# A change to a kernel

A Trainium2 kernel in raw Bass. Each change is traced through the code before it is run; then its result is given, and at the end why.

## The inputs

From the reference program:

~~~python
D_MODEL = 1024
BATCH = 1
SEQ = 256
DEPTH = 2
N_META = 16
GRID_W = 64
GLA_HEADS = 4
GLA_DK = 64
GLA_DV = 128
GLA_KEY = GLA_HEADS * GLA_DK
GLA_VAL = GLA_HEADS * GLA_DV
GLA_RANK = 16
GLA_TAU = 16.0
CHUNK = 64
ATT_HEADS = 8
ATT_KV_HEADS = 2
HEAD_DIM = 64
ATT_Q = ATT_HEADS * HEAD_DIM
ATT_KV = ATT_KV_HEADS * HEAD_DIM
Q_BLOCK = 128
ROPE_THETA = 10000.0
D_FF = 2816
EPS = 1e-6
IN_SIZES = (GLA_KEY, GLA_KEY, GLA_VAL, GLA_VAL, GLA_RANK, GLA_RANK,
            ATT_Q, ATT_KV, ATT_KV, D_MODEL, D_MODEL)
D_IN = sum(IN_SIZES)
SPLIT_POINTS = tuple(int(s) for s in np.cumsum(IN_SIZES)[:-1])
N_MIXERS = 2
N_CONV_LAYERS = (DEPTH + N_MIXERS - 1) // N_MIXERS
N_ATTN_LAYERS = DEPTH // N_MIXERS
CONV_WIDTH = 3
N_HEADS = 16
KV_LATENT = 128
N_IDX_HEADS = 8
IDX_DIM = 64
TOPK_MAX = 256
ATTN_IN_WIDTH = N_HEADS * KV_LATENT + KV_LATENT + N_IDX_HEADS * IDX_DIM + IDX_DIM + N_IDX_HEADS
N_BUCKETS = 32
MAX_DISTANCE = 128
N_GROUPS = 8
EXPERTS_PER_GROUP = 8
LN_EPS = 1e-5
def setup_inputs(seed=0):
    out = dict(first_inputs(seed))
    for name, value in second_inputs(seed + 1).items():
        if name != "x":
            out[name + "_2"] = value
    return out
def setup_inputs(seed=0):
    import zlib
    import numpy as np
    out = dict(_drawn_inputs(seed))
    spreads = {}
    factors = {'gla_gn': 3.408,
     'q_norm': 8.0,
     'k_norm': 8.0,
     'b_merge': 7.234,
     'kv_norm_g_2': 8.0,
     'kidx_ln_g_2': 6.977,
     'kidx_ln_b_2': 8.0,
     'router_bg_2': 8.0,
     'router_be_2': 8.0}
    for name, (base, spread) in spreads.items():
        noise = np.random.default_rng([zlib.crc32(name.encode()), seed]).standard_normal(out[name].shape)
        drawn = base * np.exp(spread * noise) if base else spread * noise
        out[name] = __import__('jax').numpy.asarray(drawn.astype(out[name].dtype))
    for name, factor in factors.items():
        out[name] = (out[name] * factor).astype(out[name].dtype)
    return out
~~~

## The kernel

This version passes the check below. Parts that the changes do not touch are left out, as marked.

~~~python
from contextlib import ExitStack
import numpy as np
import concourse.bass as bass
from concourse import mybir
ALU = mybir.AluOpType
ACT = mybir.ActivationFunctionType
AX = mybir.AxisListType
F32 = mybir.dt.float32
F32R = mybir.dt.float32r
I32 = mybir.dt.int32
P = 128
D = 1024
KD = D // P
SEQ, META = 256, 16
# ... lines 15 to 35 left out
HIGHS, CHUNK = 3, 1408
class Layout:
    def __init__(self):
        self.at, self.n = {}, 0
    def add(self, name, n):
        self.at[name] = (self.n, n)
        self.n += n
    def __call__(self, buf, name, rows=P):
        a, n = self.at[name]
        return buf[0:rows, a:a + n]
def const_layout():
    c = Layout()
    for name, n in (("mean_d", 128), ("eps_rms", 1), ("eps_ln", 1), ("ident", 128), ("ones", 128), ("mean128", 128),
                    ("mean64", 128), ("swap", 128), ("before", 128), ("sum4", 32), ("low", 64), ("high", 64),
# ... lines 50 to 54 left out
def small_layout():
    s = Layout()
    for name, n in (("gains", 48), ("final", 8), ("gla_b", 8), ("gla_gn", 8), ("qn", 2), ("kn", 2),
                    ("bmerge", 32), ("convk", 24), ("kvg", 1), ("kig", 1), ("kib", 1), ("rb", 144),
                    ("ln1g", 16), ("ln1b", 16), ("ln2g", 16), ("ln2b", 16), ("rel", COPIES * NH2), ("gla_w", 512)):
        s.add(name, n)
    return s
def constants():
    c = const_layout()
    out = np.zeros((P, c.n), np.float32)
    def put(name, v):
        a, n = c.at[name]
# ... lines 67 to 81 left out
    put("before", p[:, None] < p[None])
# ... lines 83 to 124 left out
class Steps:
    def __init__(self, eng, own):
        self.eng, self.own, self.sent, self.seen, self.last = eng, own, {}, {}, None
    def done(self, ins, sem=None):
        sem = sem or self.own
        self.sent[sem] = self.sent.get(sem, 0) + 1
        ins.then_inc(sem, 1)
        self.last = (sem, self.sent[sem])
    def settle(self):
        self.eng.wait_ge(*self.last)
    def need(self, sem, k=1):
        self.seen[sem] = self.seen.get(sem, 0) + k
        self.eng.wait_ge(sem, self.seen[sem])
def weight_plan(w):
# ... lines 139 to 142 left out
    def cols(label, src, ranges):
        def view(buf):
            n = sum(b - a for a, b in ranges)
            v = buf[:, 0:KD * n].rearrange("p (k n) -> p k n", k=KD)
            at, out = 0, []
            for a, b in ranges:
                out.append((v[:, :, at:at + b - a], rows(src, a, b)))
                at += b - a
# ... lines 151 to 252 left out
GATE_BANKS, WOVEN_BANK = (5, 6), 7
# ... lines 254 to 257 left out
def build_model(nc, w, cst_dram, small_dram, h0_dram, table_dram, out_dram):
    CL, SL = const_layout(), small_layout()
    with ExitStack() as ctx:
# ... lines 261 to 270 left out
        def sem(name):
            return ctx.enter_context(nc.semaphore(name))
        CST, SM = sb("CST", [P, CL.n]), sb("SM", [P, SL.n])
        H = sb("H", [P, KD, T])
        XN = sb("XN", [P, KD, T], twin=True)
        SQ = sb("SQ", [P, KD, T], twin=True)
        RS = sb("RS", [P, T])
        RW = sb("RW", [P, KD, 72])
        IDS = sb("IDS", [1, MORE + 1], I32)
        RING_B = [sb(f"wring{i}", [P, SLOT], twin=True) for i in range(RING)]
        RING_B.append(sb("wring3", [P, HIGHS * CHUNK], twin=True))
        ARENA = sb("ARENA", [P, ARENA_N], twin=True)
        bank = [ctx.enter_context(nc.psum_tensor(f"bank{i}", [P, 512], F32)) for i in range(8)]
        X2, R2 = H[:, :, 0:SEQ], XN[:, :, 0:SEQ]
        def const(name, rows=P):
            return CL(CST, name, rows)
        def small(name, rows=P):
            return SL(SM, name, rows)
        class Arena:
            def __init__(self, start=0):
                self.n = start
            def __call__(self, *shape):
                n = int(np.prod(shape))
                v = ARENA[:, self.n:self.n + n]
                self.n += n
                assert self.n <= ARENA_N, self.n
                names = "abcd"[:len(shape)]
                kw = {names[i]: shape[i] for i in range(1, len(shape))}
                return v.rearrange(f"p ({' '.join(names)}) -> p {' '.join(names)}", **kw) if kw else v
        bank_full = {e: [sem(f"bank{b}_full_{e}") for b in range(8)] for e in ("act", "dve")}
        bank_free = {e: [sem(f"bank{b}_free_{e}") for b in range(8)] for e in ("act", "dve")}
        act_step, dve_step = sem("act_step"), sem("dve_step")
        w_ready = [sem(f"w_ready{i}") for i in range(RING)]
        half_used = sem("half_sum_done")
# ... lines 305 to 311 stand in the diff
        rw_ready = sem("router_weights_ready")
        h_tile = sem("h_tile")
        sum_tile = sem("sum_tile")
        x_tile = sem("x_tile")
        sq_ready = sem("sq_ready")
        std_ready = sem("std_ready")
        xn_ready = sem("xn_ready")
        gate_scaled, silu_ready = sem("gate_scaled"), sem("silu_ready")
        hid_ready = sem("hid_ready")
        a2d, a2p = sem("act_result_for_dve"), sem("act_result_for_pe")
        d2a, d2p = sem("dve_result_for_act"), sem("dve_result_for_pe")
        rows_done = sem("products_from_other_rows_done")
        pv_done = sem("values_product_done")
        gla_ready = sem("decayed_keys_ready")
        heads_ready = sem("scaled_heads_ready")
        y_sum, y_high, y_ready = sem("merged_sum_ready"), sem("merged_high_ready"), sem("merged_ready")
        tbl_w, tbl_r = sem("bias_table_written"), sem("bias_table_read")
        ids_ready = sem("ids_ready")
        M = []
        for l in range(2):
            M.append(MoeSignals(
                w13=[sem(f"moe{l}_w13_ready{i}") for i in range(GROUP)],
                w2=[sem(f"moe{l}_w2_ready{i}") for i in range(GROUP)],
                **{k: sem(f"moe{l}_{name}") for k, name in (
                    ("sel", "select_ready"), ("g_full", "gather_full"), ("xg", "gathered"), ("up", "up_full"),
                    ("hs", "up_copied"), ("t", "turned"), ("sg", "silu_ready"), ("ht", "hidden_ready"),
                    ("y", "down_full"), ("ys", "down_copied"), ("put", "put_ready"), ("added", "added"),
                    ("ps", "put_step"), ("ss", "select_step"))}))
        stored = sem("stored")
        plan = weight_plan(w)
        where, count, owner, n = {}, [0] * RING, [None] * RING, 0
        for label, view in plan:
# ... lines 344 to 353 left out
        def chunk_views(c):
            label, k, n, view = chunks[c]
            at = c % HIGHS * CHUNK
            high = RING_B[RING][:, at:at + k * n].rearrange("p (k n) -> p k n", k=k)
# ... lines 358 to 413 left out
        def _(pe):
# ... lines 415 to 419 left out
            def products(b, reader, freer, groups):
                claim(b)
                for g in groups:
                    if g is None:
                        st.done(ins, rows_done)
                        st.settle()
# ... lines 426 to 443 left out
            def used(label):
                last_use[label] = st.last
            progress = {"chunk": 0}
            def split_sum(o, tiles, start=True, stop=True, before=None, cols=slice(0, P), again=False):
# ... lines 448 to 452 left out
                for k, (xh, xl) in enumerate(tiles):
                    if before:
                        before(k)
# ... lines 456 to 460 left out
            def chunk_done(ins, s):
                st.done(ins, s)
                chunk_use[progress["chunk"] - 1] = st.last
                last_use[chunks[progress["chunk"] - 1][0]] = st.last
# ... lines 465 to 485 left out
            def layer_norm(b):
                claim(b)
                for k in range(KD):
                    st.need(sum_tile)
                    ins = nc.tensor.matmul(bank[b][:, 0:SEQ], const("mean_d"), R2[:, k, :], start=(k == 0),
                                           stop=(k == KD - 1))
                st.done(ins, bank_full["dve"][b])
                held[b] = "dve"
                column_means(b + 1, "mean_d", rows(SQ, SEQ), "act")
            def ffn(l, j):
                n = SEQ if (l, j) == (1, 1) else T
                tiles = pairs(SQ, XN, KD, n)
                for f in range(NF):
# ... lines 499 to 501 left out
                    ins = split_sum(bank[pair][:, 0:n], tiles, before=(lambda k: st.need(xn_ready)) if f == 0 else None)
# ... lines 503 to 512 left out
                for c in range(4):
                    for h in range(2):
                        for dt in range(2):
# ... lines 516 to 518 left out
                            ins = split_sum(bank[b][:, 0:n], tiles[h * 11:h * 11 + 11], start=(h == 0), stop=(h == 1),
                                            before=(lambda f: st.need(hid_ready)) if (c, dt) == (0, 0) else None)
# ... lines 521 to 543 left out
            def mixer(l):
# ... lines 545 to 564 left out
                for i in range(4):
                    d, tile = i // 2, i % 2
                    products(4 + i, "dve", "dve",
                             [[(bank[4 + i][:, 0:T],
                                small("gla_w")[32 * d:32 * d + 16, l * 256 + tile * P:l * 256 + tile * P + P],
# ... lines 570 to 626 left out
                def chunk_scores(d):
                    g = []
                    for h in (0, 2, 1, 3):
# ... lines 630 to 632 left out
                        for t in range(2):
                            for c in range(2):
                                at = t * P + c * 64
                                g.append([(WB[64 * c:64 * c + 64, (2 * h + t) * 64:(2 * h + t) * 64 + 64],
                                           KI[hp:hp + 64, d, h // 2, at:at + 64], QD[hp:hp + 64, d, h // 2, at:at + 64])])
# ... lines 638 to 659 left out
                def head_out(h, r0):
# ... lines 661 to 664 left out
                    for c in range(4):
                        rc, t, at = 64 * (c % 2), c // 2, c * 64
                        o = WB[:, at:at + 64]
                        by_row[rc].append((o, VA[rc:rc + 64, t, h * P:h * P + P], ATT[rc:rc + 64, 2 * h + t, :]))
                        by_row[hp].append((o, ST[hp:hp + 64, 0, c, tile], QD[hp:hp + 64, 0, h // 2, at:at + 64]))
                        if c < 3:
                            by_row[hp].append((o, ST[hp:hp + 64, 1, 2 - c, tile], QD[hp:hp + 64, 1, h // 2, at:at + 64]))
# ... lines 672 to 680 left out
                    if r0 == 0:
                        st.done(ins, rows_done)
                        lower_rows[h] = st.last
# ... lines 684 to 732 left out
                for k in range(KD):
                    b = 4 + k % 4
                    claim(b)
                    chunk_done(split_sum(bank[b][:, 0:T], tiles, before=(lambda i: st.need(y_ready)) if k == 0 else None),
                               bank_full["dve"][b])
                    held[b] = "dve"
            def gated_products(kk, tiles, before=None):
                for i in range(2):
                    b = 2 + 2 * (kk % 2) + i
                    claim(b)
                    chunk_done(split_sum(bank[b][:, 0:T], tiles, before=before if i == 0 else None,
                                         cols=slice(i * P, i * P + P), again=(i == 1)), bank_full["dve"][b])
                    held[b] = "dve"
            def bias_rows():
# ... lines 747 to 749 left out
                products(2, "act", "act", [[(bank[2][:, 0:ROW], small("rel", 32), const("onehot", 32))]])
            def convolution():
                st.need(x_tile, KD)
# ... lines 753 to 759 left out
            def attention():
                v = cols_of(("d_idx",), 200)
                xs = rows(X2, SEQ)
                claim(0)
                for k, x in enumerate(xs):
                    st.need(x_tile)
# ... lines 766 to 771 left out
                products(2, "dve", "dve",
                         [[(bank[2][:, 8 * t:8 * t + 8], X2[:, k, t * P:(t + 1) * P], v[:, k, 192:200])
# ... lines 774 to 846 left out
            def experts(l):
# ... lines 848 to 850 left out
                for k in range(KD):
                    st.need(x_tile)
                    for t, b in ((0, 0), (1, 3)):
                        ins = nc.tensor.matmul(bank[b][:, 0:72], X2[:, k, t * P:(t + 1) * P], RW[:, k, :],
# ... lines 855 to 858 left out
                for q in range(4):
                    turns(4 + q, "act", "act",
                          [(bank[4 + q][:, kk * P:(kk + 1) * P],
                            X2[:, (q % 2) * 4 + kk, q // 2 * P:(q // 2 + 1) * P]) for kk in range(4)])
                st.need(d2p)
                B = bank[1]
                products(1, "dve", "dve",
                         [[(B[:, 0:64], const("before"), MA[:, 2, 0, :])],
                          [(B[:, 64:128], const("ones"), MA[:, 2, 0, :]), (B[:, 64:128], const("before"), MA[:, 2, 1, :])],
# ... lines 868 to 906 left out
                def put(b, u, first, last):
                    pe.wait_ge(m.ys, b + 1)
                    pe.wait_ge(m.put, b + 1)
                    for t in range(2):
                        for dh in range(2):
                            ins = nc.tensor.matmul(bank[2 * t + dh][:, :], PUT[64 * dh:64 * dh + 64, u % 2, t * P:(t + 1) * P],
                                                   YS[64 * dh:64 * dh + 64, :], start=first, stop=last,
# ... lines 914 to 962 left out
            layer_norm(0)
            experts(0)
            layer_norm(0)
            attention()
            layer_norm(4)
            experts(1)
            layer_norm(0)
        @block.scalar
        def _(act):
            st = Steps(act, act_step)
            A = nc.scalar.activation
            def mark(s):
                st.settle()
                st.done(act.nop(), s)
            def copy(out, b, view, s=None):
                st.need(bank_full["act"][b])
                st.done(A(out, view, ACT.Copy), s or bank_free["act"][b])
            progress = {"chunk": 0}
            def high_part():
                c = progress["chunk"]
                progress["chunk"] += 1
                s, ready, _ = where[chunks[c][0]]
                if c == 0:
                    act.wait_ge(first_gate, 16)
                else:
                    act.wait_ge(w_ready[s], ready)
                if c >= HIGHS:
                    act.wait_ge(*chunk_use[c - HIGHS])
                w_, high = chunk_views(c)
                st.done(A(rounded(high), w_, ACT.Copy), wh_ready)
            def square(k):
                st.need(h_tile)
                st.done(A(SQ[:, k, :], H[:, k, :], ACT.Square), sq_ready)
            def gained_high(k, at):
                st.done(A(rounded(SQ[:, k, :]), H[:, k, :], ACT.Copy, scale=small("gains")[:, at + k:at + k + 1]), xh_ready)
            def square_aside(k):
                st.done(A(HSQ[:, k, :], H[:, k, :], ACT.Square), sq_ready)
            def warm(func):
                at = int(func == ACT.Sqrt)
                st.done(A(WARM[:, at:at + 1], const("eps_rms"), func))
            def split_input(x, n=T):
                for k in range(KD):
                    st.need(x_made)
                    st.done(A(rounded(SQ[:, k, 0:n]), x[:, k, 0:n], ACT.Copy), xh_ready)
            def deviation(out, b, eps, n, s):
                st.need(bank_full["act"][b])
# ... lines 1009 to 1019 stand in the diff
                    act.wait_ge(h_loaded, 16)
                    for k in range(KD):
                        gained_high(k, 0)
                    for _ in range(HIGHS):
                        high_part()
                    for k in range(KD):
                        square_aside(k)
                rms_norm(n)
                warm(ACT.Silu)
                for f in range(NF):
                    if f >= 2:
                        st.need(hid_ready)
                    if f == 0:
                        high_part()
                    st.need(gate_scaled)
                    st.done(A(bank[6 + f % 2][:, 0:n], SG[:, f % 2, 0:n], ACT.Silu), silu_ready)
                    high_part()
                    if f > 0:
                        high_part()
                if first:
                    copy(BROW, 2, bank[2][:, 0:ROW])
                st.need(hid_ready, 2)
                for j in range(15):
                    if j < 13 or dense_next:
                        high_part()
                    if j >= 3 and (j - 1) % 4 >= 2:
                        k = (j - 1) // 4 * 2 + (j - 1) % 4 - 2
                        if next_gain is None:
                            square(k)
                        else:
                            st.need(h_tile)
                            gained_high(k, next_gain)
# ... lines 1052 to 1074 left out
            def gate_tile(l, g):
                b, at = GATE_BANKS[g % 2], l * 16 + g
                st.need(bank_full["act"][b])
                st.done(A((GA, GB)[g // 8][:, g % 8, :], bank[b][:, 0:T], ACT.Tanh, scale=0.5,
                          bias=small("bmerge")[:, at:at + 1]), bank_free["act"][b])
            def mixer(l):
# ... lines 1081 to 1101 left out
                st.settle()
                st.done(A(EL, EL, ACT.Exp, scale=-1.0))
                st.settle()
                st.done(A(EL, EL, ACT.Ln, bias=const("one")[:, 0:1]), a2d)
# ... lines 1106 to 1111 left out
                A(KI[:, 0], BC[:, 0:2, :], ACT.Exp, scale=-1.0)
                A(QD[:, 1], GT[:, 2:4, :], ACT.Exp)
                A(KI[:, 1], GT[:, 2:4, :], ACT.Exp, scale=-1.0)
# ... lines 1115 to 1122 left out
                for n in range(STEPS + 1):
                    if n < len(units):
# ... lines 1125 to 1127 left out
                        st.done(A(PR[0:nt, n % 3, :], bank[n % 2][0:nt, 0:T], ACT.Exp,
                                  bias=ST1[0:nt, n % 8, 0:1], accum_out=ST1[0:nt, n % 8, 1:2]), a2d)
                    if 2 <= n < STEPS and units[n - 2][1] == 2 and units[n - 2][0] % 2 == 1:
# ... lines 1131 to 1135 left out
                        mark(o_made)
# ... lines 1137 to 1139 left out
                    if n - 1 in OUT_STEPS:
                        h = OUT_STEPS.index(n - 1)
                        st.need(bank_full["act"][WOVEN_BANK])
                        st.done(A(OSQ[:, h, :], bank[WOVEN_BANK][:, 0:T], ACT.Square), sq_ready)
                        squared[l, h] = st.last
                    if n in (22, 23, 24):
                        high_part()
                st.need(bank_full["act"][0])
                st.done(A(OSTD, bank[0][:, 0:T], ACT.Sqrt, bias=const("eps_rms")), a2d)
                mark(bank_free["act"][0])
                for i in range(15):
                    if 4 <= i < 8:
                        for k in (2 * i - 8, 2 * i - 7):
                            st.need(y_sum)
                            st.done(A(rounded(GAH[:, k, :]), bank[2 + k % 4][:, 0:T], ACT.Copy), y_high)
                    high_part()
                    if i > KD:
                        st.need(h_tile)
                        gained_high(i - KD - 1, (3 * l + 2) * KD)
                        square_aside(i - KD - 1)
                last_tiles(True, (3 * l + 2) * KD)
            def convolution():
                split_input(H, SEQ)
                for k in range(KD):
                    b = 3 * (k % 2) + 1
                    st.need(bank_full["act"][b])
                    if k >= 2:
                        st.need(d2a)
                    st.done(A(CV_C[:, k % 2, :], bank[b][:, 0:SEQ], ACT.Copy), bank_free["act"][b])
                    mark(a2d)
                    for _ in range(3):
                        high_part()
                st.need(d2a, 2)
# ... lines 1173 to 1179 stand in the diff
                for m in range(4):
                    copy(QI[:, m, :], 3 + m, bank[3 + m][:, 0:SEQ])
                st.need(d2a)
                st.done(A(LG2[:, 1, :], KX, ACT.Square), a2p)
                deviation(LG2[:, 0, :], 0, "eps_rms", SEQ, a2d)
                deviation(LG2[:, 1, :], 1, "eps_ln", SEQ, a2d)
                copy(CKT, 2, bank[2][:, 0:SEQ].rearrange("p (a b) -> p a b", a=2))
                for _ in range(HIGHS):
                    high_part()
                for m in range(8):
                    copy(Q2[:, m, :], 3 + m % 4, bank[3 + m % 4][:, 0:SEQ])
                    high_part()
                for n in range(16):
                    ns = P * (n // 8 + 1)
                    st.need(bank_full["act"][n % 2])
                    st.done(A(RL[:, n % 2, 0:ns], bank[n % 2][:, 0:ns], ACT.Relu, scale=0.125), a2d)
                for m in range(8, 16):
                    copy(Q2[:, m, :], 3 + m % 4, bank[3 + m % 4][:, 0:SEQ])
                    high_part()
                units = [(h, t) for h in range(NH2) for t in range(2)]
                for n in range(len(units) + 3):
                    if n < len(units):
                        h, t = units[n]
                        ns = P * (t + 1)
                        st.need(d2a)
                        st.done(A(PR2[:, n % 3, 0:ns], LG2[:, n % 2, 0:ns], ACT.Exp,
                                  scale=-1.0, bias=ST2[:, n % 8, 1:2], accum_out=ST2[:, n % 8, 2:3]), a2d)
                    if 2 <= n < len(units) + 2:
                        m, t = n - 2, units[n - 2][1]
                        copy(PT2[:, m % 2, 0:t + 1, :], 2 + m % 2,
                             bank[2 + m % 2][:, 0:P * (t + 1)].rearrange("p (a b) -> p a b", b=P), a2p)
                    if n >= 3 and units[n - 3][1] == 1:
# ... lines 1212 to 1216 left out
                        mark(o_made)
                for _ in range(13):
                    high_part()
            def experts(l):
# ... lines 1221 to 1225 left out
                    st.done(A(x, x, ACT.Exp), a2d)
                UP, TURN, DOWN = bank[4], bank[5], bank[6]
                m = M[l]
                def rows_out(b):
                    act.wait_ge(m.y, b + 1)
                    atleast(act, m.added, b)
                    A(YS[:, :], DOWN[:, :], ACT.Copy).then_inc(m.ys, 1)
                def group(i):
                    peeled = isinstance(i, int)
                    for u in range(GROUP):
                        b = GROUP * i + u
                        act.wait_ge(m.up, b + 1)
                        atleast(act, m.t, b)
                        A(HS[:, :], UP[:, :], ACT.Copy).then_inc(m.hs, 1)
                        if peeled and u == 0:
                            for q, r in ((0, 3), (1, 0)):
                                copy(ROWS[:, 2 * q:2 * q + 2, :], r, bank[r][:, :].rearrange("p (a b) -> p a b", a=2))
                            mark(a2d)
                        else:
                            rows_out(b - 1)
                        act.wait_ge(m.t, b + 1)
                        atleast(act, m.ht, b)
                        A(SGM[:, :], TURN[:, 0:64], ACT.Silu).then_inc(m.sg, 1)
                group(0)
                rows_out(GROUP * own_and_more(act, l, group) - 1)
                for b in range(4):
                    copy(YT[:, b // 2, b % 2 * 512:b % 2 * 512 + 512], b, bank[b][:, :])
            act.wait_ge(norm_loaded, 32)
            for l in range(2):
                ffn(first=(l == 0))
                mixer(l)
# ... lines 1257 to 1269 stand in the diff
            v = nc.vector
            TT, TS, STT = v.tensor_tensor, v.tensor_scalar, v.scalar_tensor_tensor
            def mark(s):
                st.settle()
                st.done(dve.nop(), s)
            def then(ins, s=None):
                st.done(ins, s)
                st.settle()
            def bcast(x, n):
                return x.unsqueeze(1).to_broadcast([x.shape[0], n, x.shape[1]])
            def inner(x, n):
                return x.unsqueeze(2).to_broadcast([x.shape[0], x.shape[1], n])
            def normed_and_split(gain, at, out, s, n=T):
                st.need(std_ready)
                then(v.reciprocal(RS[:, 0:n], RS[:, 0:n]))
                for k in range(KD + 1):
                    if k < KD:
                        st.done(STT(out[:, k, 0:n], H[:, k, 0:n], small(gain)[:, at + k:at + k + 1], RS[:, 0:n],
                                    ALU.mult, ALU.mult), x_made)
                    if k > 0:
                        st.need(xh_ready)
                        st.done(TT(rounded(XN[:, k - 1, 0:n]), out[:, k - 1, 0:n], part(SQ[:, k - 1, 0:n]),
                                   ALU.subtract), s)
            def normed(gain, at, out, s, n=T):
                st.need(std_ready)
                then(v.reciprocal(RS[:, 0:n], RS[:, 0:n]))
# ... lines 1296 to 1318 stand in the diff
                mark(bank_free["dve"][b])
            def gained_low(k, at):
                st.need(xh_ready)
                st.done(STT(rounded(XN[:, k, :]), H[:, k, :], small("gains")[:, at + k:at + k + 1],
                            part(SQ[:, k, :]), ALU.mult, ALU.subtract), xn_ready)
            def ffn(l, j):
                if (l, j) == (0, 0):
                    for k in range(KD):
                        gained_low(k, 0)
                n = SEQ if (l, j) == (1, 1) else T
                st.need(std_ready)
                then(v.reciprocal(RS[:, 0:n], RS[:, 0:n]))
                for f in range(NF):
                    pair = 2 * ((f + 1) % 2)
                    st.need(bank_full["dve"][pair])
                    st.done(TT(SG[:, f % 2, 0:n], bank[pair][:, 0:n], RS[:, 0:n], ALU.mult), gate_scaled)
                    st.need(silu_ready)
                    then(TT(SSR[:, f % 2, 0:n], bank[6 + f % 2][:, 0:n], RS[:, 0:n], ALU.mult))
                    st.need(bank_full["dve"][pair + 1])
                    st.done(TT(HID[:, f, 0:n], SSR[:, f % 2, 0:n], bank[pair + 1][:, 0:n], ALU.mult))
                    then(TT(rounded(HIDH[:, f, 0:n]), SSR[:, f % 2, 0:n], bank[pair + 1][:, 0:n], ALU.mult),
                         bank_free["dve"][pair + 1])
                    st.done(TT(rounded(HID[:, f, 0:n]), HID[:, f, 0:n], part(HIDH[:, f, 0:n]), ALU.subtract), hid_ready)
                for c in range(4):
                    for dt in range(2):
                        b, k = (4 if c % 2 == 0 else 0) + dt, 2 * c + dt
                        st.need(bank_full["dve"][b])
                        st.done(STT(H[:, k, 0:n], bank[b][:, 0:n], 0.5, H[:, k, 0:n], ALU.mult, ALU.add), h_tile)
                        mark(bank_free["dve"][b])
                        if (l, j) == (0, 1):
                            gained_low(k, 3 * KD)
            def mixer(l):
# ... lines 1351 to 1354 left out
                if l == 0:
                    then(TS(small("bmerge"), small("bmerge"), 0.5, None, ALU.mult))
# ... lines 1357 to 1362 left out
                for i in range(4):
                    st.need(bank_full["dve"][4 + i])
                    st.done(TS(GT[:, i, :], bank[4 + i][:, 0:T], small("gla_b")[:, l * 4 + i:l * 4 + i + 1], None,
                               ALU.add), bank_free["dve"][4 + i])
                st.settle()
                st.done(TS(BC, GT, 0.0, None, ALU.min), d2a)
                for i in range(5):
                    st.need(a2d)
                    then(v.reciprocal(S2[:, i, :], S2[:, i, :]))
                    g = small("qn" if i < 4 else "kn")[:, l:l + 1]
                    st.done(STT(XR[:, i, :], QB[:, i, :], g, S2[:, i, :], ALU.mult, ALU.mult), d2p)
                st.settle()
# ... lines 1375 to 1382 left out
                then(TS(GT, GT, 1.0 / 16.0, None, ALU.mult))
                for i in range(4):
                    st.done(v.tensor_tensor_scan(BC[:, i, :], const("restart"), GT[:, i, :], 0.0, ALU.mult, ALU.add))
                st.settle()
# ... lines 1387 to 1402 left out
                for n in range(len(units) + 2):
# ... lines 1404 to 1408 left out
                    if 1 <= n <= len(units):
# ... lines 1410 to 1413 left out
                        st.done(TS(PR[0:nt, m % 3, :], PR[0:nt, m % 3, :], ST1[0:nt, s, 2:3], None, ALU.mult), d2p)
# ... lines 1415 to 1441 left out
                    if n - 1 in STATE_STEPS:
# ... lines 1443 to 1445 left out
                        for q in range(2):
# ... lines 1447 to 1457 left out
                            st.settle()
# ... lines 1459 to 1470 left out
                def head_scaled(h):
                    b = (6, 7, 0, 1)[h]
                    g = small("gla_gn")[:, l * 4 + h:l * 4 + h + 1]
# ... lines 1474 to 1482 left out
                for k in range(KD + 1):
# ... lines 1484 to 1487 left out
                        st.done(TT(bank[b][:, 0:T], bank[b][:, 0:T], GB[:, k, :], ALU.add), y_sum)
                    if k > 0:
                        b = 2 + (k - 1) % 4
                        st.need(y_high)
                        st.done(TT(rounded(GA[:, k - 1, :]), bank[b][:, 0:T], part(GAH[:, k - 1, :]), ALU.subtract),
                                y_ready)
                        mark(bank_free["dve"][b])
                for k in range(KD):
                    b = 4 + k % 4
                    st.need(bank_full["dve"][b])
                    st.done(STT(H[:, k, :], bank[b][:, 0:T], 0.5, H[:, k, :], ALU.mult, ALU.add), h_tile)
                    mark(bank_free["dve"][b])
                    gained_low(k, (3 * l + 2) * KD)
            def convolution():
                st.done(v.memset(CV_U[:, :, 0:2], 0.0))
                for k in range(KD):
                    u, o, t0 = CV_U[:, k % 2, :], CV_V[:, k, :], CV_T[:, k % 2, :]
                    b = 3 * (k % 2)
                    w_ = [small("convk")[:, j * KD + k:j * KD + k + 1] for j in range(3)]
                    st.need(a2d)
                    st.need(bank_full["dve"][b + 2])
                    then(TT(u[:, 2:SEQ + 2], CV_C[:, k % 2, :], bank[b + 2][:, 0:SEQ], ALU.mult),
                         bank_free["dve"][b + 2])
                    mark(d2a)
                    then(TS(t0, u[:, 0:SEQ], w_[0], None, ALU.mult))
                    then(STT(t0, u[:, 1:SEQ + 1], w_[1], t0, ALU.mult, ALU.add))
                    then(STT(t0, u[:, 2:SEQ + 2], w_[2], t0, ALU.mult, ALU.add))
                    st.need(bank_full["dve"][b])
                    st.done(TT(o, t0, bank[b][:, 0:SEQ], ALU.mult))
                    then(TT(rounded(CV_H[:, k, :]), t0, bank[b][:, 0:SEQ], ALU.mult), bank_free["dve"][b])
                    st.done(TT(rounded(o), o, part(CV_H[:, k, :]), ALU.subtract), d2p)
# ... lines 1519 to 1525 stand in the diff
                st.need(bank_full["dve"][1])
                st.done(v.tensor_copy(KX, bank[1][:, 0:SEQ]), d2p)
                mark(bank_free["dve"][1])
                st.need(bank_full["dve"][2])
                st.done(TS(WI, bank[2][:, 0:16].rearrange("p (a b) -> p a b", a=2), 8.0 ** -0.5, None, ALU.mult),
                        bank_free["dve"][2])
                st.need(bank_full["dve"][7])
                st.done(TT(KX, KX, bank[7][:, 0:SEQ], ALU.subtract), d2a)
                mark(bank_free["dve"][7])
                st.need(a2d)
                then(v.reciprocal(LG2[:, 0, :], LG2[:, 0, :]))
                st.done(STT(CKN, CK, small("kvg"), LG2[:, 0, :], ALU.mult, ALU.mult), d2p)
                st.need(a2d)
                then(v.reciprocal(LG2[:, 1, :], LG2[:, 1, :]))
                then(TT(KN2, KX, LG2[:, 1, :], ALU.mult))
                st.done(TS(KN2, KN2, small("kig"), small("kib"), ALU.mult, ALU.add), d2p)
                for n in range(16):
                    t, h = n // 8, n % 8
                    ns = P * (t + 1)
                    sc = SC[:, t, 0:ns]
                    acc = const("future").rearrange("p (a b) -> p a b", a=2)[:, t, 0:ns] if h == 0 else sc
                    st.need(a2d)
                    then(STT(sc, RL[:, n % 2, 0:ns], WI[:, t, h:h + 1], acc, ALU.mult, ALU.add),
                         bank_free["dve"][n % 2])
                for t in range(2):
                    ns = P * (t + 1)
                    sc, wk = SC[:, t, 0:ns], WK[:, t, 0:ns]
                    for r in range(TOPK // 8):
                        src = sc if r == 0 else wk
                        then(v.max(M8, src))
                        then(v.match_replace(wk, M8, src, LOWEST))
# ... lines 1557 to 1559 left out
                    then(TS(m, m, -BIG, BIG, ALU.mult, ALU.add))
                dve.wait_ge(tbl_r, 16 * 8)
                units = [(h, t) for h in range(NH2) for t in range(2)]
                for n in range(len(units) + 1):
                    if n < len(units):
# ... lines 1565 to 1570 left out
                        biased = st.last
                    if n >= 1:
# ... lines 1573 to 1576 left out
                        inverse = st.last
                    if n < len(units):
                        dve.wait_ge(*biased)
                        st.done(v.tensor_tensor_reduce(out=lg, in0=lg, in1=MSK[:, t, 0:ns], scale=1.0,
                                                       scalar=-LOWEST, op0=ALU.add, op1=ALU.min,
                                                       accum_out=ST2[:, s, 1:2]), d2a)
                    if n >= 1:
                        dve.wait_ge(*inverse)
                        st.done(TS(PR2[:, m % 3, 0:ms], PR2[:, m % 3, 0:ms], ST2[:, r, 3:4], None, ALU.mult), d2p)
# ... lines 1586 to 1593 left out
            def experts(l):
                rb = small("rb")[:, l * 72:l * 72 + 72]
# ... lines 1596 to 1604 left out
                st.settle()
# ... lines 1606 to 1633 left out
                mark(bank_free["dve"][1])
# ... lines 1635 to 1640 left out
                def payments():
# ... lines 1642 to 1645 left out
                    then(TS(pay1, exv, 1.0, None, ALU.add))
# ... lines 1647 to 1649 left out
                def rows_of_slots():
                    for i in range(8):
                        x = (slots[:, 0:2], slots[:, 2:4], pay1, pay2)[i // 2][:, i % 2, :]
                        st.done(TS(DG[:, i, :], const("ident"), x, None, ALU.mult), d2p if i == 7 else None)
                    then(TT(CNT[:, 3, :], CNT[:, 1, :], const("ident")[:, 0:64], ALU.mult))
                    then(v.tensor_reduce(CNT[:, 4, 0:1], CNT[:, 3, :], AX.X, ALU.add))
                    st.done(TS(CMB[0:64, :], const("blocks", 64), CNT[0:64, 4, 0:1], None, ALU.is_ge), d2p)
                    then(TS(CNT[:, 4, 4:8], const("groups"), CNT[:, 1, NE - 1:NE], None, ALU.is_lt))
                    then(v.tensor_reduce(CNT[:, 4, 8:9], CNT[:, 4, 4:8], AX.X, ALU.add))
                    for u in range(GROUP):
                        then(TS(PC[:, u:u + 1], const("row32"), float(SLOTS * u), None, ALU.add))
                    st.need(bank_full["dve"][2])
                    st.done(TS(IDS[0:1, 0:MORE], bank[2][0:1, 0:MORE], float(NE - 1), None, ALU.min))
                    st.done(v.tensor_copy(IDS[0:1, MORE:MORE + 1], CNT[0:1, 4, 8:9]), ids_ready)
                    st.settle()
                    mark(bank_free["dve"][2])
                    st.need(a2d)
                def select(i, done_before):
                    atleast(dve, m.ss, done_before)
                    atleast(dve, m.g_full, 2 * i)
                    for t in range(2):
                        TS(GS[:, t, :], const("iota"), SLC[:, t:t + 1], None, ALU.is_equal).then_inc(m.ss, 1)
# ... lines 1672 to 1676 left out
                    TS(SLC, SLC, float(-GROUP * SLOTS), None, ALU.add).then_inc(m.ss, 1)
                select(0, 0)
                payments()
                def group(i):
# ... lines 1681 to 1683 left out
                        if half == 0:
                            atleast(dve, m.up, GROUP * i)
                        src = bank[6] if first and half == 1 else GATHER
                        v.tensor_copy(XG[:, 4 * half:4 * half + 4, :],
                                      src[:, :].rearrange("p (a b) -> p a b", a=4)).then_inc(m.xg, 1)
                    if first:
                        rows_of_slots()
                    select(i + 1, 3 + 4 * i)
                    for u in range(GROUP):
                        b = GROUP * i + u
                        atleast(dve, m.added, b - 1)
                        o = PUT[:, u % 2, :]
                        STT(o, ROWS[:, 0, :], PC[:, u:u + 1], ROWS[:, 2, :], ALU.is_equal, ALU.mult).then_inc(m.ps, 1)
                        atleast(dve, m.put, b)
                        STT(PUT2, ROWS[:, 1, :], PC[:, u:u + 1], ROWS[:, 3, :], ALU.is_equal, ALU.mult).then_inc(m.ps, 1)
                        dve.wait_ge(m.ps, 2 * b + 2)
                        TT(o, o, PUT2, ALU.add).then_inc(m.put, 1)
                        dve.wait_ge(m.sg, b + 1)
                        atleast(dve, m.y, b)
                        TT(HT, SGM, TURN[:, 64:128], ALU.mult).then_inc(m.ht, 1)
                    dve.wait_ge(m.put, GROUP * i + GROUP)
                    TS(PC, PC, float(GROUP * SLOTS), None, ALU.add).then_inc(m.ss, 1)
                group(0)
                own_and_more(dve, l, group)
                for k in range(KD):
                    sum_from(4 + k % 4, k)
            dve.wait_ge(h_loaded, 16)
            dve.wait_ge(norm_loaded, 32)
            for l in range(2):
                ffn(l, 0)
                mixer(l)
# ... lines 1715 to 1729 stand in the diff
            def low_parts(first, n):
                for c in range(first, first + n):
                    low, high = chunk_views(c)
                    pool.wait_ge(wh_ready, c + 1)
                    st.done(nc.gpsimd.tensor_tensor(rounded(low), low, part(high), ALU.subtract), wl_ready)
            n_q, n_out = (len([c for c in chunks if c[0][0] == kind]) for kind in ("d_q", "d_out"))
            at = len(chunks) - n_q - n_out
            def low_outputs(o, high, n, first=0):
                for h in range(first, n):
                    st.need(o_made)
                    st.done(nc.gpsimd.tensor_tensor(rounded(o[:, h, :]), o[:, h, :], part(high[:, h, :]),
                                                    ALU.subtract), xl_ready)
            done = 0
            for l in range(2):
                n_ffn = len([c for c in chunks if c[0][0] in ("up", "down") and c[0][1:3] == (l, 0)])
                low_parts(done, n_ffn)
                low_outputs(BT, BTH, 3)
                low_parts(done + n_ffn, HIGHS)
                low_outputs(BT, BTH, 4, 3)
                n_mixer = len([c for c in chunks if c[0][0] in ("pa", "pb", "out") and c[0][1] == l])
                low_parts(done + n_ffn + HIGHS, n_mixer + n_ffn - HIGHS)
                done += 2 * n_ffn + n_mixer
            low_parts(done, at - done)
            pool.wait_ge(tbl_w, 16 * COPIES)
            pool.wait_ge(x_tile, x_at["attention"])
            for h in range(0, NH2, 4):
                for t, dst in ((0, BIAS0), (1, BIAS1)):
                    n = P * (t + 1)
                    src = table_dram[h:h + 4, 0:P * (PITCH - 1)].rearrange("h (p x) -> p h x", x=PITCH - 1)
                    pool.dma_start(dst[:, h:h + 4, :], src[:, :, 255 - P * t:255 - P * t + n]).then_inc(tbl_r, 16)
            st.need(xa_ready)
            st.done(nc.gpsimd.tensor_tensor(rounded(R2), X2, part(SQ[:, :, 0:SEQ]), ALU.subtract), xl_ready)
            low_parts(at, n_q + HIGHS)
            low_outputs(O2, O2H, NH2)
            low_parts(at + n_q + HIGHS, n_out - HIGHS)
        @block.sync
        def _(sp):
# ... lines 1767 to 1786 left out
            for label, view in plan:
                s, _, before = where[label]
                if view is None:
# ... lines 1790 to 1796 left out
                    first = before
# ... lines 1798 to 1813 left out
                if before is not None:
                    sp.wait_ge(*last_use[before])
# ... lines 1816 to 1821 left out
            for k in range(0, KD, 2):
                sp.wait_ge(x_tile, x_at["end"] - KD + k + 2)
                sp.dma_start(out_dram[:, k:k + 2], X2[:, k:k + 2]).then_inc(stored, 16)
# ... lines 1825 to 1827 left out
def pack_smalls(x):
    s = small_layout()
    out = np.zeros((P, s.n), np.float32)
    def put(name, v):
        a, n = s.at[name]
# ... lines 1833 to 1850 left out
    for name in ("ln1g", "ln1b", "ln2g", "ln2b"):
        put(name, tiles(x[f"{name[:3]}_{name[3]}_2"]))
    put("rel", np.tile(x["rel_bias_2"], (1, COPIES)))
    a, _ = s.at["gla_w"]
# ... lines 1855 to 1874 left out
~~~

## The check

Each version is built for the chip and then run in the instruction-level simulator with its race detector on. The run must end, and the outputs must be finite and agree with the reference within bounds. A version can fail by a data race, a semaphore race, a deadlock, NaN or inf, wrong values, a read of memory that it has not written, or a refusal by the build. The simulator fills memory that was never written with NaN and refuses most reads of bytes that still belong to an earlier tile.

## Change 1, to the kernel above

~~~diff
--- before.py
+++ after.py
@@ -305,7 +305,8 @@
         wh_ready, wl_ready = sem("weights_high_ready"), sem("weights_low_ready")
         x_made, xh_ready, xl_ready = sem("split_input_ready"), sem("input_high_ready"), sem("input_low_ready")
         xa_ready, o_made = sem("attention_input_high_ready"), sem("head_output_ready")
-        x_at = {}
+        x_at = {"attention": 3 * KD, "end": 5 * KD}
+        x_scaled = sem("scaled_tile")
         h_loaded, norm_loaded, small_loaded = sem("h_loaded"), sem("norm_constants_loaded"), sem("smalls_loaded")
         first_gate = sem("first_gate_weights_loaded")
         cst_loaded = sem("constants_loaded")
@@ -1009,11 +1010,16 @@
                 st.done(A(out, bank[b][:, 0:n], ACT.Sqrt, bias=const(eps)), s)
             def rms_norm(n=T):
                 deviation(RS[:, 0:n], 7, "eps_rms", n, std_ready)
-            def layer_norm(b):
+            def layer_norm(b, gain, bias, i):
                 for k in range(KD):
                     st.need(d2a)
                     st.done(A(SQ[:, k, 0:SEQ], R2[:, k, :], ACT.Square), sq_ready)
                 deviation(RS[:, 0:SEQ], b + 1, "eps_ln", SEQ, std_ready)
+                for k in range(KD):
+                    at = i * KD + k
+                    st.need(x_scaled)
+                    st.done(A(X2[:, k, :], R2[:, k, :], ACT.Identity, scale=small(gain)[:, at:at + 1],
+                              bias=small(bias)[:, at:at + 1]), x_tile)
             def ffn(first=False, dense_next=False, next_gain=None, n=T):
                 if first:
                     warm(ACT.Sqrt)
@@ -1173,7 +1179,7 @@
                 for _ in range(5):
                     high_part()
             def attention():
-                st.need(x_made)
+                act.wait_ge(x_tile, x_at["attention"])
                 st.done(A(rounded(SQ[:, :, 0:SEQ]), X2, ACT.Copy), xa_ready)
                 st.need(d2a)
                 st.done(A(LG2[:, 0, :], CK, ACT.Square), a2p)
@@ -1257,13 +1263,13 @@
                 ffn(dense_next=True, next_gain=3 * KD if l == 0 else None, n=T if l == 0 else SEQ)
             rms_norm(SEQ)
             convolution()
-            layer_norm(0)
+            layer_norm(0, "ln1g", "ln1b", 0)
             experts(0)
-            layer_norm(0)
+            layer_norm(0, "ln2g", "ln2b", 0)
             attention()
-            layer_norm(4)
+            layer_norm(4, "ln1g", "ln1b", 1)
             experts(1)
-            layer_norm(0)
+            layer_norm(0, "ln2g", "ln2b", 1)
         @block.vector
         def _(dve):
             st = Steps(dve, dve_step)
@@ -1296,23 +1302,15 @@
                 for k in range(KD):
                     st.done(STT(out[:, k, 0:n], H[:, k, 0:n], small(gain)[:, at + k:at + k + 1], RS[:, 0:n],
                                 ALU.mult, ALU.mult), s)
-            def layer_norm(b, gain, bias, i):
+            def layer_norm(b):
                 st.need(bank_full["dve"][b])
                 for k in range(KD):
                     st.done(TT(R2[:, k, :], R2[:, k, :], bank[b][:, 0:SEQ], ALU.subtract), d2a)
                 mark(bank_free["dve"][b])
                 st.need(std_ready)
                 then(v.reciprocal(RS[:, 0:SEQ], RS[:, 0:SEQ]))
-                for k in range(KD + 1):
-                    if k < KD:
-                        st.done(TT(R2[:, k, :], R2[:, k, :], RS[:, 0:SEQ], ALU.mult))
-                        scaled = st.last
-                    if k > 0:
-                        at = i * KD + k - 1
-                        dve.wait_ge(*before)
-                        st.done(TS(X2[:, k - 1, :], R2[:, k - 1, :], small(gain)[:, at:at + 1],
-                                   small(bias)[:, at:at + 1], ALU.mult, ALU.add), x_tile)
-                    before = scaled
+                for k in range(KD):
+                    st.done(TT(R2[:, k, :], R2[:, k, :], RS[:, 0:SEQ], ALU.mult), x_scaled)
             def sum_from(b, k):
                 st.need(bank_full["dve"][b])
                 st.done(STT(R2[:, k, :], X2[:, k, :], ALPHA, bank[b][:, 0:SEQ], ALU.mult, ALU.add), sum_tile)
@@ -1519,7 +1517,6 @@
                 for k in range(KD):
                     sum_from(6 + k % 2, k)
             def attention():
-                mark(x_made)
                 st.need(bank_full["dve"][0])
                 st.done(v.tensor_copy(CK, bank[0][:, 0:SEQ]), d2a)
                 mark(bank_free["dve"][0])
@@ -1715,15 +1712,13 @@
                 ffn(l, 1)
             normed_and_split("final", 0, H, x_tile, SEQ)
             convolution()
-            layer_norm(0, "ln1g", "ln1b", 0)
+            layer_norm(0)
             experts(0)
-            layer_norm(0, "ln2g", "ln2b", 0)
-            x_at["attention"] = st.sent[x_tile]
+            layer_norm(0)
             attention()
-            layer_norm(4, "ln1g", "ln1b", 1)
+            layer_norm(4)
             experts(1)
-            layer_norm(0, "ln2g", "ln2b", 1)
-            x_at["end"] = st.sent[x_tile]
+            layer_norm(0)
         @block.gpsimd
         def _(pool):
             st = Steps(pool, None)
~~~

### Trace

1. The diff in order.
- Semaphores: `x_at` becomes the constant `{"attention": 3 * KD, "end": 5 * KD}`; semaphore `x_scaled` is new.
- ACT `layer_norm(b, gain, bias, i)`: eight new `Identity` activations read `R2[:, k, :]` (XN) and SM columns, write `X2[:, k, :]` (H), wait on `x_scaled`, increment `x_tile`.
- ACT `attention`: `st.need(x_made)` becomes `act.wait_ge(x_tile, x_at["attention"])`.
- ACT call list: four calls get gain, bias and index.
- DVE `layer_norm(b)`: the gain/bias `TS` is gone; the `RS` multiply now increments `x_scaled`.
- DVE `attention`: `mark(x_made)` is gone.
- DVE call list: arguments and the two `x_at[...]` assignments are gone.

2. Do the constants match the counts? `normed_and_split("final", 0, H, x_tile, SEQ)` sends `s` for k = 1..8, giving 8. Each layer norm adds 8: 16, 24, then attention; 32, 40. `x_at["attention"]` = 24 and `x_at["end"]` = 40. The SP waits are `40 - 8 + k + 2` = 34, 36, 38, 40, each one covering the two tiles stored. The scalar block reads `x_at` before the vector block is traced, and the entry now exists at that point. Closed.

3. PE waits on `x_tile`: convolution 8, experts(0) 9..16, attention 17..24, experts(1) 25..32 in printed lines. `need` counts `seen`, not `sent`, so a changed producer does not disturb it. Tile k of experts(0) waits for 9+k, which is ACT's increment for tile k. Closed.

4. Can two producers of `x_tile` meet one wait out of order? DVE sends 1..8 in the final norm, ACT sends 9..40. ACT's first send follows `st.need(x_scaled)`. Before that, DVE had to pass `bank_full["dve"][0]`, which PE sends after `sum_tile`, after convolution, which began with `st.need(x_tile, KD)` = 8. All eight DVE increments have therefore been observed before any ACT increment. Each wait has one possible set of increments. ACT is strict FIFO per the Trainium skill (TensorE page, queue depths), and the four batches are further separated by PE chains. Closed.

5. `Steps` keeps `sent` per engine. On ACT `sent[x_tile]` starts at 0, so after the first norm ACT's `st.last` is (x_tile, 8) while the semaphore is at 16. Would a `settle` then pass too early? It would: any `settle` or `mark` directly after an ACT norm would be empty. After norms 2 and 4 come `attention`, and the end of the program. `attention` opens with an absolute wait for 24, not `settle`, then `st.done(..., xa_ready)` resets `last`. After norms 1 and 3 comes `experts`; lines 1221 to 1225 are left out, the first printed `st.done` there goes to `a2d`, and later `mark(a2d)` follows a `copy`, whose `last` is a `bank_free` count. No printed `settle` uses the weak pair. Within the norm nothing settles.

6. Trip through the first norm. DVE: `TT(R2 - bank)` k=0..7 sends `d2a`; ACT squares, PE averages, ACT `deviation` writes RS and sends `std_ready`; DVE `then(v.reciprocal(...))` settles, so RS is visible to the multiplies. Multiply k reads R2[k], written by the subtraction, which `mark(bank_free["dve"][b])` had settled. Does it overwrite R2[k] while ACT squares it? `deviation` waits for bank b+1, whose means need all eight `sq_ready`; so squares have completed. Multiply k completes, `x_scaled` = k+1; ACT's need for k is k+1. Middle trip k=3: 4 and 4. Last norm: 25..32 on both sides. Read-after-write on R2 closes on `st.need(x_scaled)`.

7. Write-after-read on X2. ACT overwrites `H[:, k, 0:256]`. Readers before it: DVE `sum_from` reads X2[k] and sends `sum_tile`; PE `layer_norm` waits eight of these before `bank_full["dve"]`, which precedes DVE's subtraction and `x_scaled`. PE reads of X2 (router matmuls, `turns`) precede that in PE program order, and the skill states matmuls complete in order. The Pool's `tensor_tensor(rounded(R2), X2, ...)` sends `xl_ready`; its PE wait is in left-out lines, but the subsequent rewriting of R2 by DVE needed the same order in the old code. ACT's own attention copy reads X2, and its `xa_ready` is waited by Pool. Closed on printed lines apart from that hidden wait.

8. Who reads X2 next, now that DVE did not write it? `sum_from` on DVE waits only for `bank_full["dve"][b]`. In experts(0) PE passed all eight `x_tile` waits before it filled the banks that `sum_from` reads, so those banks imply ACT's X2 writes. In attention, PE's `for k, x in enumerate(xs): st.need(x_tile)` does it as well. `sum_from` also overwrites R2[k], which ACT's Identity reads; the same chain covers this. The Pool write of R2 in attention follows `pool.wait_ge(x_tile, 24)`. Closed.

9. `x_made`: the removed increment and removed need were one for one. DVE sends x_made 8 per split; ACT `split_input` needs 8. After attention no printed line needs `x_made`. ACT's new wait for 24 is on its own increments, already issued, and also orders all X2 writes before the `SQ` copy. DVE lost a settle with the `mark`, but its following line waits `bank_full["dve"][0]`, which is behind `x_tile` and so behind `x_scaled`. No gap.

10. Are the gain columns loaded for ACT? ACT's printed waits are `norm_loaded` and `h_loaded`; `ln1g` sits late in SM, possibly under `small_loaded`. The old DVE `TS` read those same columns with no DMA wait between the multiply and itself, so DVE was already ordered behind the load before the multiply now sending `x_scaled`. ACT inherits it. Index: i=1, k=7 gives column 15 of 16. Closed.

11. Is the instruction legal and equal? ACTIVATE computes `func(scale * in + bias)`, with [128,1] pointers allowed for both; `small(gain)[:, at:at+1]` is that. `Identity` is a 1 ULP function, in every set as filler. Inputs and outputs are SBUF. The single-rounding FMA differs from mult-then-add by a last bit; a router or index tie could in principle flip, but values this close are within what the reference comparison already meets.

12. Deadlock? DVE after the norm waits on PE, PE on `x_tile`, ACT on `x_scaled` already sent by DVE. `high_part` calls are not inside the norm, so chunk order is unchanged. No cycle. RS: the next `deviation` into RS follows new sums, which follow `x_tile`, which follows each RS reader.

13. Weighing: counts, both producers' order, and all RAW/WAR pairs on H, XN, RS close. The riskiest access is DVE's `sum_from` reading ACT-written X2, closed by PE's `st.need(x_tile)` ahead of `bank_full["dve"]`. What remains is an unseen `settle` in ACT `experts` and the two-engine increments of `x_tile`. The forecast is a pass.

Verdict before the run: it passes the check (chance of passing: 86 in 100).

### Result

The version passed the check. It also gave the right result on a Trainium2 chip.

## Why change 1 passed

A near version failed with a data race:

~~~text
RaceCondition: Single-core race (core 0)
READ(H) without proper synchronization with prior op WRITE(H) which is Activation instruction #942, but this READ is only synchronized with Activation instructions through #941.
Prior Instruction I-14834 : ACT Activation wait:S[scaled_tile]>=9 out=[dt.float32@H_set:[[2176, 128], [1, 256]]] in=[dt.float32@XN_set:[[2176, 128], [1, 256]], dt.float32@SM_set+327:[[983, 128], [1, 1]], dt.float32@SM_set+311:[[983, 128], [1, 1]], 0] func=ActivationFunctionType.Identity  update:S[x_tile]++1
[cut]
~~~

From that version to this one:

~~~diff
--- before.py
+++ after.py
@@ -1180,5 +1180,5 @@
                     high_part()
             def attention():
-                st.settle()
+                act.wait_ge(x_tile, x_at["attention"])
                 st.done(A(rounded(SQ[:, :, 0:SEQ]), X2, ACT.Copy), xa_ready)
                 st.need(d2a)
~~~

The weak place is ACT's own read of `X2` in `attention`. ACT now writes `X2[:, k, :]` in `layer_norm`, and `st.done(A(rounded(SQ[:, :, 0:SEQ]), X2, ACT.Copy), xa_ready)` reads those bytes next. `act.wait_ge(x_tile, x_at["attention"])` waits for 3 * 8 = 24: 8 from DVE's final norm, plus 8 from each of ACT's first two layer norms.

The near version had `st.settle()` there. `Steps` counts `sent` per engine, so ACT's `last` was `(x_tile, 16)`, though the semaphore also carries DVE's 8. A value of 16 is reached when the first layer norm ends. The second norm's eight writes were therefore not covered.

The message fits. The unsynchronized write waits for `S[scaled_tile]>=9`, which is k = 0 of the second norm, and reads SM as `scale` and `bias`. It names a READ(H) without identifying the reading instruction; that is likely the `SQ` copy, since only its wait differs.

The deciding rule comes from the code: `settle` waits on an engine's own count, which equals the semaphore value only while no other engine has incremented that semaphore. The message shows that the checker wants the wait even between two ACT instructions. In the kernel before the change, DVE sent all of `x_tile`, and `mark(x_made)` settled on DVE before ACT copied.

The trace in hindsight. The forecast was right. Step 5 decided it: it found that ACT's `st.last` lags `x_tile` by DVE's 8 and that "any `settle` or `mark` directly after an ACT norm would be empty", which is the near version's fault. Step 9 named the wait for 24 that closes it. Step 9 has one false clause: the 24 is not made of ACT's own increments alone, since 8 are DVE's and 16 are ACT's, as step 4 has it; its conclusion still holds. Step 13 ranked `sum_from` as the riskiest access, while the near run points to the read in ACT's `attention`. Step 5's doubt about `experts` rested on left-out lines, step 7's Pool ordering on a hidden PE wait, step 10 on the old DVE order, and step 11's tolerance on a guess. The pass settles these for the checker; the chip run gave the right result.

To carry over. When work that increments a semaphore moves to a second engine while the first still sends part of it, recompute every wait built from a per-engine count, such as `settle`, against the total of both senders.
